# A change to a kernel

A Trainium2 kernel in Tile. Each change is traced through the code before it is run; then its result is given, and at the end why.

## The inputs

From the reference program:

~~~python
D_MODEL = 2048
BATCH = 1
SEQ = 256
DEPTH = 2
N_MIXERS = 4
HEAD_DIM = 128
GROUP_WIDTH = D_MODEL // N_MIXERS
MIX_WIDTH = N_MIXERS * GROUP_WIDTH
N_HEADS = GROUP_WIDTH // HEAD_DIM
Q_BLOCK = 128
ROPE_THETA = 10000.0
RMS_EPS = 1e-6
NEG_INF = -1e30
CMP_LEN = 32
CMP_STRIDE = 16
CMP_HIDDEN = HEAD_DIM
SEL_LEN = 64
SEL_TOPN = 16
WINDOW = 512
FORCED_BONUS = 1e6
MLA_Q_RANK = 384
MLA_KV_RANK = 128
MLA_NOPE = 128
MLA_ROPE = 64
MLA_V = 128
IN_WIDTH = sum(width for _, width in IN_SPLITS)
kernel_name = "hybrid_sb_nsa_fox_mla_layer"
_drawn_inputs = setup_inputs
def setup_inputs(seed: int = 0) -> dict:
    key = jax.random.key(seed)
    ks = jax.random.split(key, 17)
    f32 = jnp.float32
    def normal(k, shape, scale):
        return jax.random.normal(k, shape, f32) * scale
    def gain(k, shape):
        return 1.0 + 0.02 * jax.random.normal(k, shape, f32)
    flat = CMP_LEN * HEAD_DIM
    return {
        "x": normal(ks[0], (BATCH, SEQ, D_MODEL), 1.0),
        "pre_norm_g": gain(ks[1], (DEPTH, D_MODEL)),
        "post_norm_g": gain(ks[2], (DEPTH, D_MODEL)),
        "w_in": normal(ks[3], (DEPTH, D_MODEL, IN_WIDTH), D_MODEL ** -0.5),
        "b_in": normal(ks[4], (DEPTH, IN_WIDTH), 0.02),
        "w_out": normal(ks[5], (DEPTH, MIX_WIDTH, D_MODEL), MIX_WIDTH ** -0.5),
        "fox_forget_bias": jax.random.uniform(ks[6], (DEPTH, N_HEADS), f32, 1.0, 4.0),
        "nsa_cmp_pos_k": normal(ks[7], (DEPTH, CMP_LEN, HEAD_DIM), 0.02),
        "nsa_cmp_w1_k": normal(ks[8], (DEPTH, flat, CMP_HIDDEN), flat ** -0.5),
        "nsa_cmp_w2_k": normal(ks[9], (DEPTH, CMP_HIDDEN, HEAD_DIM), CMP_HIDDEN ** -0.5),
        "nsa_cmp_pos_v": normal(ks[10], (DEPTH, CMP_LEN, HEAD_DIM), 0.02),
        "nsa_cmp_w1_v": normal(ks[11], (DEPTH, flat, CMP_HIDDEN), flat ** -0.5),
        "nsa_cmp_w2_v": normal(ks[12], (DEPTH, CMP_HIDDEN, HEAD_DIM), CMP_HIDDEN ** -0.5),
        "mla_q_norm_g": gain(ks[13], (DEPTH, MLA_Q_RANK)),
        "mla_w_uq": normal(ks[14], (DEPTH, MLA_Q_RANK, N_HEADS * (MLA_NOPE + MLA_ROPE)), MLA_Q_RANK ** -0.5),
        "mla_kv_norm_g": gain(ks[15], (DEPTH, MLA_KV_RANK)),
        "mla_w_ukv": normal(ks[16], (DEPTH, MLA_KV_RANK, N_HEADS * (MLA_NOPE + MLA_V)), MLA_KV_RANK ** -0.5),
    }
def setup_inputs(seed=0):
    import zlib
    import numpy as np
    out = dict(_drawn_inputs(seed))
    spreads = {}
    factors = {'nsa_cmp_pos_k': 64.0, 'nsa_cmp_pos_v': 20.152, 'mla_q_norm_g': 8.0, 'mla_kv_norm_g': 8.0}
    for name, (base, spread) in spreads.items():
        noise = np.random.default_rng([zlib.crc32(name.encode()), seed]).standard_normal(out[name].shape)
        drawn = base * np.exp(spread * noise) if base else spread * noise
        out[name] = jnp.asarray(drawn.astype(out[name].dtype))
    for name, factor in factors.items():
        out[name] = (out[name] * factor).astype(out[name].dtype)
    return out
~~~

## The kernel

This version passes the check below. Parts that the changes do not touch are left out, as marked.

~~~python
from collections import deque
import numpy as np
import concourse.bass as bass
import concourse.bacc as bacc
import concourse.tile as tile
from concourse import mybir
# ... lines 7 to 12 stand in the diff
PSUM = bass.MemoryType.PSUM
D = 2048
S = 256
P = 128
L = 2
H = 4
# ... lines 19 to 21 left out
NEG = -1e30
SCALE = 128.0 ** -0.5
SCALE_MLA = 192.0 ** -0.5
SB_Q, SB_K, SB_V, SB_G = 0, 512, 1024, 1536
NSA_Q, NSA_KC, NSA_KW, NSA_G = 2048, 2560, 3072, 3340
FOX_Q, FOX_K, FOX_V, FOX_F, FOX_G = 3852, 4364, 4876, 5388, 5392
MLA_C, MLA_KR, MLA_G = 5904, 6416, 6480
CST = {}
def _layout():
# ... lines 31 to 37 stand in the diff
NCST = _layout()
def _constants():
    f = np.float32
    c = np.zeros((P, NCST), f)
    def put(name, v):
        a, b = CST[name]
        c[:, a:b] = np.asarray(v, f).reshape(P, b - a)
# ... lines 45 to 59 left out
    diag = np.where(i[None, :] <= i[:, None], 0.0, NEG)
    put("mask", np.concatenate([diag, np.zeros((P, P)), diag], 1))
    q = np.arange(S).reshape(2, P)
    n = np.arange(32)
    ok = (n[None, None, :] < 15) & (n[None, None, :] * 16 + 31 <= q[:, :, None])
    put("cadd", np.where(ok, 0.0, NEG).transpose(1, 0, 2))
    put("cmul", ok.astype(f).transpose(1, 0, 2))
    put("ntri", np.where(i[:, None] >= i[None, :], -1.0, 0.0))
# ... lines 68 to 85 stand in the diff
        self.kr, self.eng, self.key, self.base, self.per = kr, eng, key, base, per
    def __getattr__(self, name):
        f = getattr(self.eng, name)
# ... lines 89 to 97 left out
class Done:
    def __init__(self, kr):
        self.kr, self.t = kr, {}
    def add(self, key):
# ... lines 102 to 106 left out
        self.kr, self.eng = kr, eng
        self.issued = self.moved = 0.0
    def dma_start(self, out, src):
        n = 4
        for d in out.shape:
            n *= d
        self.issued = max(self.issued + 460, self.kr.dep)
        self.moved = max(self.moved, self.issued + 700) + n / 355
        self.came = self.moved + 900
        self.eng.dma_start(out, src)
# ... lines 117 to 122 left out
class Stream:
    RAW, BUFS = 3, 8
    def __init__(self, kr):
        self.kr = kr
# ... lines 127 to 130 left out
        self.parts = {}
# ... lines 132 to 136 left out
        kr = self.kr
# ... lines 138 to 156 left out
        kr = self.kr
        p, kk = divmod(self.his, 2)
# ... lines 159 to 169 left out
    def lo(self):
        kr = self.kr
        p, kk = divmod(self.los, 2)
        raw, w = self.raw[p]
        hi, lo = self.parts[p]
# ... lines 175 to 181 left out
    def tick(self, n=1):
        top = 2 * min(self.freed + self.BUFS - self.spare, len(self.specs))
        for _ in range(n):
            late = self.los - 2 * self.used < 4
# ... lines 186 to 198 left out
        self.kr.pt = max(self.kr.pt, self.end[2 * p], self.end[2 * p + 1] - 600)
        self.used += 1
        return self.parts[p]
    def free(self, n=1):
        for _ in range(n):
            del self.parts[self.freed]
            self.freed += 1
class Kernel:
    def __init__(self, nc, tc, a, pools):
        self.nc, self.tc, self.a = Engines(self, nc), tc, a
        self.__dict__.update(pools)
# ... lines 210 to 219 stand in the diff
        self.step()
        self.ws.tick()
    def now(self, at=0.0):
        self.dep = max(self.pt, at)
    def count(self, key, ns):
        self.clk[key] = max(self.clk[key], self.dep) + ns
        self.dep = self.clk[key] + 60
    def behind(self, key):
        return self.clk[key] - self.pt
    def step(self):
# ... lines 230 to 236 stand in the diff
                try:
                    ns = next(task[1])
                    task[0] = max(self.pt + ns, self.dep + 100)
                    if task[2]:
                        task[0] = self.pt
# ... lines 242 to 244 left out
                return True
        return False
    def spawn(self, gen, urgent=False):
# ... lines 248 to 261 stand in the diff
            yield 0
        task[2] = False
    def finish(self, key=None):
        n = 0
        while self.tasks if key is None else not self.done.at(key) <= self.pt:
            if not self.step():
                self.ws.tick()
                self.pt += 100
            n += 1
            assert n < 5000, key
    def pe(self, ns):
        self.pt += ns
        self.dep = max(self.dep, self.pt)
    def later(self, loads, key):
        def run(f, last):
            self.now()
            f()
            if last:
                self.done.t[key] = self.nc.sync.came
        for i, f in enumerate(loads):
            self.ws.side.append(lambda f=f, last=(i == len(loads) - 1): run(f, last))
    def consts(self):
        nc = self.nc
        self.ident = self.one.tile([P, P], F32, name="ident")
        nc.vector.memset(self.ident, 1.0)
        nc.gpsimd.affine_select(self.ident, self.ident, pattern=[[1, P]], compare_op=OP.is_equal, fill=0.0,
# ... lines 288 to 298 stand in the diff
        a, b = CST[name]
        return self.cst[:, a:b]
    def c3(self, name, n):
        return self.c(name).rearrange("p (t c) -> p t c", t=n)
    def bcast(self, src1d):
        t = self.bc.tile([P, 512], F32, name="bct")
        off = 0
        for s in src1d if isinstance(src1d, list) else [src1d]:
            w = s.shape[-1]
            self.nc.sync.dma_start(t[:, off:off + w],
# ... lines 309 to 320 stand in the diff
        if tag == "sp":
            t = self.ps.tile([P, 512], F32, name="sp", bufs=2)
        else:
            t = self.ps.tile([P, 512], F32, name="op", bufs=2)
        return t
# ... lines 326 to 337 left out
    def split(self, hi, lo, src):
        self.nc.scalar.activation(hi, src, AF.Copy)
        self.nc.vector.tensor_sub(lo, src, hi.bitcast(F32))
    def sigmoid(self, e, x):
        nc = self.nc
        nc.scalar.activation(e, x, AF.Exp, scale=-1.0)
        nc.scalar.activation(e, e, AF.Ln, bias=1.0)
        nc.scalar.activation(e, e, AF.Exp, scale=-1.0)
# ... lines 346 to 362 left out
    def turning(self, l, t, xt, new=None, after=None, came=None):
        nc = self.nc
        def steps(task):
# ... lines 366 to 369 left out
            for i in range(4):
# ... lines 371 to 386 left out
                for k in range(4):
                    kk = i * 4 + k
                    h = self.hcat[kk // 2][:, kk % 2, :]
                    hl.append((h[:, t * P:(t + 1) * P], h[:, S + t * P:S + (t + 1) * P]))
                    nc.scalar.activation(hl[k][0], ps[:, k * P:(k + 1) * P], AF.Copy, scale=g[:, kk:kk + 1])
                for k in range(4):
                    kk = i * 4 + k
                    nc.vector.scalar_tensor_tensor(hl[k][1], ps[:, k * P:(k + 1) * P], g[:, kk:kk + 1],
                                                   hl[k][0].bitcast(F32), op0=OP.mult, op1=OP.subtract)
# ... lines 396 to 402 stand in the diff
        if after is not None:
            after()
        ss = self.sm.tile([P, 4], F32, name="ni_ss")
        for i in range(4):
            junk = self.t512("junk")
            nc.scalar.activation(junk, self.part(xt, i), AF.Square, accum_out=ss[:, i:i + 1])
            yield 0
        if t == 0:
            self.rc_next = self.zp.tile([P, 2], F32, name="rc", bufs=2)
            self.rr_next = self.zp.tile([P, S], F32, name="rr", bufs=2)
        r = self.rc_next[:, t:t + 1]
        self.rsqrt(r, ss[:, 3:4], D, self.part_sums(ss))
        yield 0
        rep = self.t256("rep")[:, :P]
        nc.vector.tensor_copy(rep, r.to_broadcast([P, P]))
        yield 0
        yield from self.take(task, "op")
        tp = self.bank("op")
        nc.tensor.transpose(tp[:, :P], rep, self.ident)
        self.pe(107)
        nc.vector.tensor_copy(self.rr_next[:, t * P:(t + 1) * P], tp[:, :P])
        self.give("op")
        self.done.add(("r", l, t))
# ... lines 426 to 441 left out
    def accs(self, n):
        r = []
        for _ in range(n):
            m = self.mm.tile([P, 512], F32, name="mm")
            r.append(m)
        return r
    def chunk(self, blocks, evac):
# ... lines 449 to 454 stand in the diff
                    self.mm_t(row[0], hi, lo, b[1], ks)
                    if last:
                        evac(i, 0, row[0])
                else:
                    for t in range(2):
                        self.mm_k(row[t][:, :b[2]], self.h_at(ks, t), hi, lo, b[1], b[2], ks == 0, last)
# ... lines 461 to 466 stand in the diff
        acc = self.accs(2)
        dst = self.slot("kgrp").rearrange("p (t c) -> p t c", t=2)
        held = []
        def run(ks, t):
            self.finish(("h", l, t, ks // 2))
# ... lines 472 to 484 left out
        bias = self.k_bias(l, cols)
# ... lines 486 to 492 left out
        self.spawn(out, urgent=True)
# ... lines 494 to 502 left out
        for kk in range(2):
# ... lines 504 to 511 left out
        for kk in range(2):
# ... lines 513 to 524 left out
    def t_group(self, l, bias0, scale=None, gate=None, need=()):
        nc = self.nc
        dst = self.slot("tgrp")
        def evac(i, _, acc):
            d = dst[:, i * S:(i + 1) * S]
            u = self.evac_t(d, acc)
            def rest(task):
                for key in need:
                    yield from self.until(task, key)
                nc.vector.tensor_mul(d, u, self.rr)
                if gate is None:
                    yield 0
                    nc.scalar.activation(d, d, AF.Identity, bias=self.cols[:, bias0 + i:bias0 + i + 1],
                                         scale=1.0 if scale is None else scale)
                self.done.add((l, bias0, i))
            self.spawn(rest, urgent=True)
        self.chunk([("T", i * P) for i in range(4)], evac)
        if gate is not None:
            def silu(task):
                for hp in range(2):
                    sl = slice(hp * 512, (hp + 1) * 512)
                    for hh in range(2):
                        yield from self.until(task, (l, bias0, hp * 2 + hh))
                    e = self.t512("sig")
                    for hh in range(2):
                        c = bias0 + hp * 2 + hh
                        nc.scalar.activation(e[:, hh * S:(hh + 1) * S], dst[:, hp * 512 + hh * S:hp * 512 + (hh + 1) * S],
                                             AF.Exp, bias=self.ncols[:, c:c + 1], scale=-1.0)
                    nc.scalar.activation(e, e, AF.Ln, bias=1.0)
                    nc.scalar.activation(e, e, AF.Exp, scale=-1.0)
                    yield 0
                    for hh in range(2):
                        c = bias0 + hp * 2 + hh
                        d = dst[:, hp * 512 + hh * S:hp * 512 + (hh + 1) * S]
                        nc.vector.scalar_tensor_tensor(d, d, self.cols[:, c:c + 1], e[:, hh * S:(hh + 1) * S],
                                                       op0=OP.add, op1=OP.mult)
                    self.gate[gate, hp] = dst[:, sl]
                    self.done.add((l, "gate", gate, hp))
            self.spawn(silu)
# ... lines 564 to 574 stand in the diff
    def rope(self, dst, x, co, si, n, d):
        nc = self.nc
        half = d // 2
        tmp = self.t512("ropet")
        tmp = tmp[:, :n * d].rearrange("p (n d) -> p n d", n=n)
        nc.gpsimd.tensor_mul(tmp[:, :, :half], x[:, :, half:],
                             si[:, None, :half].to_broadcast([P, n, half]))
        nc.gpsimd.tensor_mul(tmp[:, :, half:], x[:, :, :half],
# ... lines 583 to 624 stand in the diff
        nc.tensor.matmul(o, v0, pt[:, :256], start=start, stop=False, skip_group_check=True)
        nc.tensor.matmul(o[:, 128:256], v1, pt[:, 256:384], start=False, stop=stop, skip_group_check=True)
        self.pe(650)
    def mix(self, l, g, hp, o):
        nc = self.nc
        m = self.t512("mixt")
        nc.vector.tensor_mul(m, o, self.gate[g, hp])
        m3 = m.rearrange("p (k c) -> p k c", k=2)
        if g not in self.mxh:
            self.mxh[g] = self.big.tile([P, 4, S], F32R, name="mxh", tag="big")
# ... lines 635 to 665 stand in the diff
            self.ci[name] = r
            r += n
        for name, v in (("posk", a["nsa_cmp_pos_k"][l]), ("posv", a["nsa_cmp_pos_v"][l])):
            loads.append(lambda r=r, v=v: nc.sync.dma_start(rows[r:r + 32, :], v))
            self.ci[name] = r
            r += 32
        ci = self.ci
        ci["sbg"], ci["foxqk"] = ci["sbqk"] + 12, ci["nsag"] + 4
        assert r <= 124
        self.later(loads, (l, "rows"))
        def turn(task):
# ... lines 677 to 680 left out
            self.cols_of[l] = self.zp.tile([P, P], F32, name="cols", bufs=2)
            nc.vector.tensor_copy(self.cols_of[l], tp[:, :P])
            nc.vector.tensor_scalar(self.cols_of[l][:, 124:128], self.cols_of[l][:, 0:4], SCALE, None, op0=OP.mult)
            self.ncols_of[l] = self.zp.tile([P, P], F32, name="ncols", bufs=2)
# ... lines 685 to 688 left out
    def mla(self, l, cq):
        nc = self.nc
        m = self.m = {}
        def pre(task):
# ... lines 693 to 702 left out
            for t in range(2):
# ... lines 704 to 706 left out
                for i, (a, b) in enumerate(((0, 384), (384, 512))):
                    nc.scalar.activation(junk[:, a:b], cq[:, t, a:b], AF.Square, scale=(b - a) ** -0.5,
                                         accum_out=ss[:, i:i + 1])
# ... lines 710 to 765 left out
            for t in range(2):
                o = self.bank("op")
# ... lines 768 to 770 left out
                nc.scalar.activation(v[:, t, :], o, AF.Copy)
                yield 0
# ... lines 773 to 784 stand in the diff
                  self.c3("cosr", 2)[:, t, :], self.c3("sinr", 2)[:, t, :], 4, 64)
        self.m["q3", t] = q3
    def mla_rope(self, l, nb):
        nc = self.nc
        m = self.m
        def rope(task):
            krs = []
            yield from self.until(task, "cst")
# ... lines 793 to 809 left out
                nc.vector.tensor_copy(m["qrT"][:, :, t * P:(t + 1) * P],
                                      tp[:, :256].rearrange("p (i c) -> p i c", i=2))
                nc.vector.tensor_copy(m["krT"][:, t * P:(t + 1) * P], tp[:, 256:384])
# ... lines 813 to 816 left out
    def nsa_kv(self, l):
        nc = self.nc
        b = self.bcast(self.a["b_in"][l, NSA_KC + 256:NSA_KC + 512])
        ci = self.ci["cmp"]
        sn = self.big.tile([P, 4, S], F32, name="sn", tag="big")
        self.sel, self.nkT = sn[:, 0:2, :], sn[:, 2:4, :]
# ... lines 823 to 843 left out
        def compress(task):
            yield from self.until(task, (l, "mla"))
            for i, (w1, w2) in enumerate((("nsa_cmp_w1_k", "nsa_cmp_w2_k"), ("nsa_cmp_w1_v", "nsa_cmp_w2_v"))):
# ... lines 847 to 861 left out
                for q in range(4):
                    yield from self.until(task, (l, "w1", i, q))
                    for j in range(8):
                        g = 32 * (j % 4)
                        nc.tensor.matmul(hp[g:g + 32, :P], blks[i][:, q * 8 + j, :], ws[q][:, j * P:(j + 1) * P],
                                         start=(q == 0 and j < 4), stop=(q == 3 and j >= 4),
                                         tile_position=(0, g), skip_group_check=True)
# ... lines 869 to 875 left out
                nc.tensor.matmul(h2[:, :P], hs, self.c("rep"), start=True, stop=True)
# ... lines 877 to 885 left out
                if i == 0:
# ... lines 887 to 891 left out
                    tp = self.bank("op")
                    nc.tensor.transpose(tp[:, :P], k1, self.ident)
                    nc.vector.tensor_copy(c, tp[:, :P])
                    self.kcT = c
                else:
                    nc.vector.tensor_copy(c, o[:, :P])
                    self.vc = c
                self.give("op")
# ... lines 900 to 911 stand in the diff
                self.rope(qq, q[:, t, :].rearrange("p (h d) -> p h d", h=4), self.c3("cos", 2)[:, t, :],
                          self.c3("sin", 2)[:, t, :], 4, P)
                qs.append(qq)
                yield 0
                yield from self.take(task, "sp")
                tp = self.bank("sp")
                for h in range(4):
                    nc.tensor.transpose(tp[:, h * P:(h + 1) * P], qq[:, h, :], self.ident)
                self.pe(430)
                nc.scalar.activation(q4[:, :, t * P:(t + 1) * P], tp.rearrange("p (h c) -> p h c", h=4),
                                     AF.Copy)
                self.give("sp")
            yield 0
            self.done.add((l, "nsa_q"))
        self.spawn(turn)
    def nsa_keys(self, l, nb):
        nc = self.nc
        br = self.sm.tile([P, 2, 12], F32, name="br")
        nc.scalar.activation(br, nb[:, :, 256:268], AF.Exp, scale=-1.0)
        nc.vector.tensor_scalar(br, br, 1.0, None, op0=OP.add)
        nc.vector.reciprocal(br, br)
        self.br = br.rearrange("p t (h b) -> p t h b", b=3)
        kT = self.nkT
        def turn(task):
            for t in range(2):
                kk = self.t256("kk").rearrange("p (i d) -> p i d", i=2)
# ... lines 938 to 951 left out
    def nsa_cmp(self, l):
        nc = self.nc
        def probs(task):
# ... lines 955 to 958 left out
            cp = self.bank("sp")
# ... lines 960 to 970 left out
            mx = self.sm.tile([P, 8], F32, name="cmx")
# ... lines 972 to 974 left out
            su = self.sm.tile([P, 8], F32, name="csu")
# ... lines 976 to 984 left out
            for t in range(2):
                nc.tensor.transpose(cp[:, t * P:(t + 1) * P],
                                    pc[:, t * 4:(t + 1) * 4, :].rearrange("p h n -> p (h n)"), self.ident)
            self.pe(220)
            self.pcT = self.zp.tile([P, S], F32, name="pcT", bufs=1)
            nc.vector.tensor_copy(self.pcT, cp[:, :S])
            self.give("sp")
# ... lines 992 to 1023 stand in the diff
                             skip_group_check=True)
# ... lines 1025 to 1079 stand in the diff
            x = self.slot("x")
            for j in range(2):
                c = i * 1024 + j * 512
                self.nc.sync.dma_start(x[:, j * 512:(j + 1) * 512], src[t * P:(t + 1) * P, c:c + 512])
            xs.append(x)
        return xs
    def out_proj(self, l, xsrc, dst):
# ... lines 1087 to 1091 left out
        def run(acc, i, w, toks):
            g, hp = ORDER[i]
# ... lines 1094 to 1143 left out
        for i in range(first, 8):
            run(acc, i, held[i], (1,))
            self.ws.free()
        evac(acc, 3, 1, g)
        post(1, xs[1])
    def layer(self, l, xsrc, dst):
        self.mxh, self.mxl, self.gate = {}, {}, {}
# ... lines 1151 to 1180 stand in the diff
            self.finish()
_NAMES = ("x", "pre_norm_g", "post_norm_g", "w_in", "b_in", "w_out", "fox_forget_bias",
          "nsa_cmp_pos_k", "nsa_cmp_w1_k", "nsa_cmp_w2_k", "nsa_cmp_pos_v", "nsa_cmp_w1_v", "nsa_cmp_w2_v",
          "mla_q_norm_g", "mla_w_uq", "mla_kv_norm_g", "mla_w_ukv")
def body(nc, tc, a, out):
    pools = {}
    from contextlib import ExitStack
    with ExitStack() as st:
        for name, bufs in (("one", 1), ("raw", Stream.RAW), ("whi", Stream.BUFS), ("wlo", Stream.BUFS), ("big", 20), ("bc", 3),
                           ("zp", 2), ("sm", 2)):
# ... lines 1191 to 1195 left out
        kr = Kernel(nc, tc, a, pools)
        kr.ws = Stream(kr)
# ... lines 1198 to 1216 left out
        kr.ws.load()
        for c in range(2, 4):
            for t in range(2):
# ... lines 1220 to 1227 stand in the diff
        kr.layer(1, x1, out)
def kernel(x, pre_norm_g, post_norm_g, w_in, b_in, w_out, fox_forget_bias,
           nsa_cmp_pos_k, nsa_cmp_w1_k, nsa_cmp_w2_k, nsa_cmp_pos_v, nsa_cmp_w1_v, nsa_cmp_w2_v,
           mla_q_norm_g, mla_w_uq, mla_kv_norm_g, mla_w_ukv):
    given = (x, pre_norm_g, post_norm_g, w_in, b_in, w_out, fox_forget_bias,
# ... lines 1233 to 1244 left out
~~~

## The check

Each version is built for the chip and then run in the instruction-level simulator with its race detector on. The run must end, and the outputs must be finite and agree with the reference within bounds. A version can fail by a data race, a semaphore race, a deadlock, NaN or inf, wrong values, a read of memory that it has not written, or a refusal by the build. The simulator fills memory that was never written with NaN and refuses most reads of bytes that still belong to an earlier tile. Tile gives a tile its slot at its first write; tiles of one tag take their slots in the order in which the code first writes them, while other ready work may be reordered; a deadlock over slots is found when the kernel is built. The race detector takes semaphore waits and drains, with what follows from them, as order. Queue order serves between TensorE's matmuls and transposes, except in the row-tile case below; on another engine it does not order a compute instruction's write after an earlier compute instruction's read, whatever the distance. It also counts as data races, when nothing orders them, two engines on one PSUM bank and 32-partition quadrant, reads included; two matmuls from different row tiles of one tiling mode into one bank and quadrant; and two Pool instructions in which different Q7 cores both read or both write the same 16 partitions, the cores being counted from each operand's start partition. A wait on an engine's compute instruction covers its earlier compute instructions. Most reads of SBUF or PSUM bytes last written under another tensor's name are refused, padding included.

## Change 1, to the kernel above

~~~diff
--- before.py
+++ after.py
@@ -7,6 +7,7 @@
 from concourse.bass_utils import run_bass_kernel_spmd
 F32 = mybir.dt.float32
 F32R = mybir.dt.float32r
+BF16 = mybir.dt.bfloat16
 AF = mybir.ActivationFunctionType
 OP = mybir.AluOpType
 AX = mybir.AxisListType
@@ -31,7 +32,7 @@
     off = 0
     for name, w in (("cos", 256), ("sin", 256), ("cosr", 128), ("sinr", 128),
                     ("cosc", 128), ("sinc", 128), ("mask", 384), ("cadd", 64), ("cmul", 64),
-                    ("ntri", 128), ("nones", 128), ("rep", 128), ("tri1", 256), ("sel", 4)):
+                    ("rep", 128), ("tri1", 256), ("sel", 7), ("ntri", 128), ("nones", 128)):
         CST[name] = (off, off + w)
         off += w
     return off
@@ -68,18 +69,20 @@
     put("nones", -np.ones((P, P)))
     put("tri1", np.concatenate([(i[:, None] <= i[None, :]).astype(f), np.ones((P, P))], 1))
     put("rep", (i[:, None] % 32 == i[None, :] % 32).astype(f))
-    sel = np.zeros((P, 4))
+    sel = np.zeros((P, 7))
     for h in range(4):
-        sel[h, h] = 1.0
-        sel[32 + h, h] = 1.0
+        for p in range(3):
+            for r in (4 * p + h, 32 + 4 * p + h):
+                sel[r, h] = 1.0
+                sel[r, 4 + p] = 1.0
     put("sel", sel)
     return c
 ORDER = [("mla", 0), ("mla", 1), ("nsa", 0), ("nsa", 1), ("sb", 0), ("sb", 1), ("fox", 0), ("fox", 1)]
 ROW0 = {"sb": 0, "nsa": 4, "fox": 8, "mla": 12}
-CHUNKS = [[(MLA_C, 512)], [(MLA_G, 512)], [(NSA_KW, 268), (MLA_KR, 64), (FOX_F, 4)], [(NSA_KC, 512)],
-          [(NSA_Q, 512)], [(NSA_G, 512)], [(SB_Q, 512)], [(SB_K, 512)], [(SB_V, 512)], [(SB_G, 512)],
+CHUNKS = [[(MLA_C, 512)], [(NSA_Q, 512)], [(NSA_KW, 268), (MLA_KR, 64), (FOX_F, 4)], [(MLA_G, 512)],
+          [(NSA_KC, 512)], [(NSA_G, 512)], [(SB_Q, 512)], [(SB_K, 512)], [(SB_V, 512)], [(SB_G, 512)],
           [(FOX_Q, 512)], [(FOX_K, 512)], [(FOX_V, 512)], [(FOX_G, 512)]]
-LAG = 1500
+LAG = 1000
 MAJOR = 6
 class Timed:
     def __init__(self, kr, eng, key, base, per):
@@ -210,10 +213,12 @@
         self.pt = self.dep = 0.0
         self.clk = {"v": 0.0, "s": 0.0, "g": 0.0}
         self.tasks = []
+        self.negr = None
+        self.hold = False
         self.free = {"sp": 2, "op": 2}
         self.freed = []
         self.done = Done(self)
-        self.cols_of, self.ncols_of, self.ci = {}, {}, {}
+        self.cols_of, self.ncols_of, self.fb, self.ci = {}, {}, {}, {}
         self.hcat, self.turn = {}, {}
     def pump(self, ns):
         self.pt += ns
@@ -230,7 +235,7 @@
         for f in [f for f in self.freed if f[0] <= self.pt]:
             self.freed.remove(f)
             self.free[f[1]] += 1
-        slow = max(self.behind("v"), self.behind("s")) > LAG
+        slow = self.hold or max(self.behind("v"), self.behind("s")) > LAG
         for i, task in enumerate(self.tasks):
             if task[0] <= self.pt and not (slow and not task[3]):
                 self.now()
@@ -248,14 +253,14 @@
         task = [self.pt, None, False, urgent]
         task[1] = gen(task)
         self.tasks.append(task)
-    def take(self, task, tag):
-        while not self.free[tag]:
+    def take(self, task, tag, n=1):
+        while self.free[tag] < n:
             task[2] = True
             yield 0
         task[2] = False
-        self.free[tag] -= 1
-    def give(self, tag):
-        self.freed.append((self.dep + 100, tag))
+        self.free[tag] -= n
+    def give(self, tag, n=1):
+        self.freed += [(self.dep + 100, tag)] * n
     def until(self, task, key):
         while not self.done.at(key) <= self.pt:
             task[2] = True
@@ -288,11 +293,11 @@
                                 base=0, channel_multiplier=-1)
         self.mhalf = self.one.tile([P, 2], F32, name="mhalf")
         nc.gpsimd.memset(self.mhalf, -0.5)
-        self.cst = self.one.tile([P, NCST], F32, name="cst")
-        self.fcb = self.one.tile([64, S], F32, name="fcb")
-        nc.vector.memset(self.fcb, 1.0)
-        self.fca = self.one.tile([64, S], F32, name="fca")
-        nc.vector.memset(self.fca, 1.0)
+        self.cst = self.one.tile([P, NCST - 2 * P], F32, name="cst")
+        self.fcb = self.one.tile([64, S], BF16, name="fcb")
+        nc.gpsimd.memset(self.fcb, 1.0)
+        self.fca = self.one.tile([64, S], BF16, name="fca")
+        nc.gpsimd.memset(self.fca, 1.0)
         self.lfp = self.one.tile([P, 2, 64], F32, name="lfp")
         nc.vector.memset(self.lfp, 0.0)
     def c(self, name):
@@ -309,12 +314,12 @@
                                      bass.AP(tensor=s.tensor, offset=s.offset, ap=[[0, P], [1, w]]))
             off += w
         return t
-    def t512(self, name):
-        return self.zp.tile([P, 512], F32, name=name, tag="t512", bufs=4)
-    def t256(self, name):
-        return self.zp.tile([P, 256], F32, name=name, tag="t256", bufs=6)
+    def t512(self, name, dt=F32):
+        return self.zp.tile([P, 512], dt, name=name, tag="t512", bufs=6)
+    def t256(self, name, dt=F32):
+        return self.zp.tile([P, 256], dt, name=name, tag="t256", bufs=6)
     def t384(self, name):
-        return self.zp.tile([P, 384], F32, name=name, tag="t384", bufs=5)
+        return self.zp.tile([P, 384], F32, name=name, tag="t384", bufs=4)
     def slot(self, name):
         return self.big.tile([P, 1024], F32, name=name, tag="big")
     def bank(self, tag):
@@ -396,7 +401,7 @@
                 self.give("sp")
                 self.done.add(("h", l, t, i))
                 yield 0
-            self.spawn(lambda task: self.factor(task, l, t, xt, after), urgent=True)
+            self.spawn(lambda task: self.factor(task, l, t, xt, after))
         self.spawn(steps, urgent=True)
     def factor(self, task, l, t, xt, after):
         nc = self.nc
@@ -449,6 +454,7 @@
         acc = [self.accs(1 if b[0] == "T" else 2) for b in blocks]
         for ks in range(NK // 2):
             last = ks == NK // 2 - 1
+            self.hold = last
             hi, lo = self.ws.get()
             for i, (b, row) in enumerate(zip(blocks, acc)):
                 if b[0] == "T":
@@ -461,6 +467,7 @@
                         if last:
                             evac(i, t, row[t])
             self.ws.free()
+        self.hold = False
     def first_chunk(self, l, cols):
         w = sum(n for _, n in cols)
         major = MAJOR if l else 0
@@ -564,11 +571,13 @@
         return dst, [(l, bias0, i) for i in range(4)]
     def k_bias(self, l, cols):
         return self.bcast([self.a["b_in"][l, c0:c0 + n] for c0, n in cols])
-    def k_group(self, l, cols):
+    def k_group(self, l, cols, need=None):
         w = sum(n for _, n in cols)
         b = self.k_bias(l, cols)
         dst = self.slot("kgrp").rearrange("p (t c) -> p t c", t=2)
         def evac(i, t, acc):
+            if need is not None:
+                self.finish(need)
             self.k_out(dst[:, t, :w], acc[:, :w], t, b[:, :w])
         self.chunk([("K", 0, w)], evac)
         return dst
@@ -583,42 +592,54 @@
                              si[:, None, half:].to_broadcast([P, n, half]))
         nc.vector.tensor_mul(dst, x, co[:, None, :].to_broadcast([P, n, d]))
         nc.vector.tensor_add(dst, dst, tmp)
-    def attend(self, pairs, scale, o, v0, v1, start, stop, gate=None):
-        nc = self.nc
-        sp = self.bank("sp")
-        n = len(pairs)
-        for a, q0, s1 in ((0, 0, 128), (128, 128, 256)):
-            for i, (q, k) in enumerate(pairs):
-                nc.tensor.matmul(sp[:, a:a + s1], q[:, q0:q0 + P], k[:, :s1], start=(i == 0),
-                                 stop=(i == n - 1))
-        self.pe(650 * n)
-        z = self.t384("z")
-        mx = self.sm.tile([P, 2], F32, name="mx", bufs=4)
-        nm = self.sm.tile([P, 2], F32, name="nm", bufs=4)
-        su = self.sm.tile([P, 2], F32, name="su", bufs=4)
+    def attend(self, items, scale):
+        nc = self.nc
+        sps = [self.bank("sp") for _ in items]
+        n = len(items[0][0])
+        for i in range(n):
+            for a, q0, s1 in ((0, 0, 128), (128, 128, 256)):
+                for sp, (pairs, *_) in zip(sps, items):
+                    q, k = pairs[i]
+                    nc.tensor.matmul(sp[:, a:a + s1], q[:, q0:q0 + P], k[:, :s1], start=(i == 0 and a == 0),
+                                     stop=(i == n - 1), skip_group_check=True)
+                    self.pe(1.7 * s1 if q.dtype == F32 else 0.43 * s1)
+        zs, sums = [], []
         m = self.c("mask")
-        for i, (a, b) in enumerate(((0, 128), (128, 384))):
-            nc.vector.tensor_tensor_reduce(z[:, a:b], sp[:, a:b], m[:, a:b], 1.0, NEG, OP.add, OP.max,
-                                           mx[:, i:i + 1])
-        nc.vector.tensor_scalar(nm, mx, -scale, None, op0=OP.mult)
+        halves = ((0, 128), (128, 384))
+        for sp in sps:
+            z = self.t384("z")
+            mx = self.sm.tile([P, 2], F32, name="mx", bufs=4)
+            nm = self.sm.tile([P, 2], F32, name="nm", bufs=4)
+            su = self.sm.tile([P, 2], F32, name="su", bufs=4)
+            for i, (a, b) in enumerate(halves):
+                nc.vector.tensor_tensor_reduce(z[:, a:b], sp[:, a:b], m[:, a:b], 1.0, NEG, OP.add, OP.max,
+                                               mx[:, i:i + 1])
+            nc.vector.tensor_scalar(nm, mx, -scale, None, op0=OP.mult)
+            yield 0
+            for i, (a, b) in enumerate(halves):
+                nc.scalar.activation(z[:, a:b], z[:, a:b], AF.Exp, bias=nm[:, i:i + 1], scale=scale,
+                                     accum_out=su[:, i:i + 1])
+            zs.append(z)
+            sums.append(su)
         yield 0
-        for i, (a, b) in enumerate(((0, 128), (128, 384))):
-            nc.scalar.activation(z[:, a:b], z[:, a:b], AF.Exp, bias=nm[:, i:i + 1], scale=scale,
-                                 accum_out=su[:, i:i + 1])
+        for z, su, item in zip(zs, sums, items):
+            nc.vector.reciprocal(su, su)
+            if item[-1] is not None:
+                nc.vector.tensor_mul(su, su, item[-1])
+            for i, (a, b) in enumerate(halves):
+                nc.vector.tensor_scalar(z[:, a:b], z[:, a:b], su[:, i:i + 1], None, op0=OP.mult)
         yield 0
-        nc.vector.reciprocal(su, su)
-        if gate is not None:
-            nc.vector.tensor_mul(su, su, gate)
-        for i, (a, b) in enumerate(((0, 128), (128, 384))):
-            nc.vector.tensor_scalar(z[:, a:b], z[:, a:b], su[:, i:i + 1], None, op0=OP.mult)
+        pts = []
+        for sp, z in zip(sps, zs):
+            for i in range(3):
+                nc.tensor.transpose(sp[:, i * P:(i + 1) * P], z[:, i * P:(i + 1) * P], self.ident)
+            self.pe(330)
+            pt = self.t384("pt")
+            nc.scalar.activation(pt, sp[:, :384], AF.Copy)
+            pts.append(pt)
         yield 0
-        for i in range(3):
-            nc.tensor.transpose(sp[:, i * P:(i + 1) * P], z[:, i * P:(i + 1) * P], self.ident)
-        self.pe(330)
-        pt = self.t384("pt")
-        nc.scalar.activation(pt, sp[:, :384], AF.Copy)
-        yield 0
-        self.pv(o, v0, v1, pt, start, stop)
+        for pt, (_, o, v0, v1, start, stop, _) in zip(pts, items):
+            self.pv(o, v0, v1, pt, start, stop)
         yield 0
     def pv(self, o, v0, v1, pt, start=True, stop=True):
         nc = self.nc
@@ -635,31 +656,33 @@
             self.mxl[g] = self.big.tile([P, 4, S], F32R, name="mxl", tag="big")
         self.split(self.mxh[g][:, hp * 2:hp * 2 + 2, :], self.mxl[g][:, hp * 2:hp * 2 + 2, :], m3)
         self.done.add((l, "mix", g, hp))
-    def lanes(self, l, g, head, need=()):
+    def lanes(self, l, g, heads, need=(), banks=1):
         for hp in range(2):
             def lane(task, hp=hp):
                 for key in need:
                     yield from self.until(task, key)
                 yield from self.take(task, "op")
-                yield from self.take(task, "sp")
+                yield from self.take(task, "sp", banks)
                 o = self.bank("op")
-                for hh in range(2):
-                    yield from head(hp * 2 + hh, o[:, hh * S:(hh + 1) * S])
-                self.give("sp")
+                o = [o[:, hh * S:(hh + 1) * S] for hh in range(2)], o
+                yield from heads(hp, o[0])
+                self.give("sp", banks)
                 yield from self.until(task, (l, "gate", g, hp))
-                self.mix(l, g, hp, o)
+                self.mix(l, g, hp, o[1])
                 self.give("op")
             self.spawn(lane)
     def vectors(self, l):
         nc, a = self.nc, self.a
         rows = self.zp.tile([P, P], F32, name="rows", bufs=1)
+        fb = self.fb[l] = self.zp.tile([P, 4], F32, name="fb")
+        v = a["fox_forget_bias"][l]
         nc.gpsimd.memset(rows, 0.0)
         b = a["b_in"][l]
         lay = [("sbqk", b[0:2048]), ("cmp", b[NSA_KC:NSA_KC + 256]), ("nsag", b[NSA_G:NSA_G + 1536]),
                ("foxg", b[FOX_G:FOX_G + 512]), ("mlag", b[MLA_G:MLA_G + 512]),
                ("qng", a["mla_q_norm_g"][l]), ("kvng", a["mla_kv_norm_g"][l])]
         r = 0
-        loads = []
+        loads = [lambda v=v: nc.sync.dma_start(fb, bass.AP(tensor=v.tensor, offset=v.offset, ap=[[0, P], [1, H]]))]
         for name, v in lay:
             n = v.shape[-1] // P
             loads.append(lambda r=r, n=n, v=v: nc.sync.dma_start(rows[r:r + n, :], v.rearrange("(r c) -> r c", c=P)))
@@ -773,12 +796,17 @@
             self.give("op")
             self.done.add((l, "mla"))
         self.spawn(pre)
-        def head(h, o):
-            r0, hp = 64 * (h % 2), h // 2
-            return self.attend([(m["qn"][:, h * S:(h + 1) * S], m["kn"][:, h * S:(h + 1) * S]),
-                                (m["qrT"][r0:r0 + 64, hp, :], m["krT"][r0:r0 + 64, :])], SCALE_MLA, o,
-                               m["v"][:, 0, h * P:(h + 1) * P], m["v"][:, 1, h * P:(h + 1) * P], True, True)
-        self.mla_head = head
+        def heads(hp, o):
+            items = []
+            for hh in range(2):
+                h = 2 * hp + hh
+                r = slice(64 * hh, 64 * hh + 64)
+                items.append(([(m["qn"][:, h * S:(h + 1) * S], m["kn"][:, h * S:(h + 1) * S]),
+                               (m["qrT"][r, hp, :], m["krT"][r, :])], o[hh],
+                              m["v"][:, 0, h * P:(h + 1) * P], m["v"][:, 1, h * P:(h + 1) * P],
+                              hh == 0, True, None))
+            return self.attend(items, SCALE_MLA)
+        self.mla_heads = heads
     def rope_q(self, t, qr):
         q3 = self.t256("q3")
         self.rope(q3.rearrange("p (h d) -> p h d", h=4), qr.rearrange("p (h d) -> p h d", h=4),
@@ -900,12 +928,16 @@
                 yield 0
             self.done.add((l, "cmp"))
         self.spawn(compress)
-    def nsa_q(self, l):
-        nc = self.nc
-        q = self.k_group(l, [(NSA_Q, 512)])
+    def nsa_q(self, l, need):
+        nc = self.nc
+        q = self.k_group(l, [(NSA_Q, 512)], need)
         self.nqT = self.slot("nqT")
         q4 = self.nqT.rearrange("p (h c) -> p h c", h=4)
         def turn(task):
+            yield from self.until(task, "cst")
+            if self.negr is None:
+                self.negr = self.one.tile([P, 2 * P], F32R, name="negr")
+                nc.scalar.activation(self.negr, self.neg, AF.Copy)
             qs = []
             for t in range(2):
                 qq = self.t512("qq").rearrange("p (h d) -> p h d", h=4)
@@ -992,32 +1024,38 @@
             yield 0
             self.done.add((l, "nsa_c"))
         self.spawn(probs)
-    def nsa_head(self, nb):
-        def head(h, o):
-            q = self.nqT[:, h * S:(h + 1) * S]
-            self.nc.tensor.matmul(o, self.vc[32 * h:32 * h + 32, :], self.pcT[32 * h:32 * h + 32, :], start=True,
-                                  stop=False, skip_group_check=True, tile_position=(32 * h, 0))
+    def nsa_heads(self, nb):
+        def heads(hp, o):
+            for hh in range(2):
+                h = 2 * hp + hh
+                r = slice(32 * h, 32 * h + 32)
+                self.nc.tensor.matmul(o[hh], self.vc[r, :], self.pcT[r, :], start=(hh == 0), stop=False,
+                                      skip_group_check=True, tile_position=(32 * h, 0))
             self.pe(430)
-            yield from self.attend([(q, self.nkT[:, 0, :])], SCALE, o, self.sel[:, 0, P:], self.sel[:, 1, P:],
-                                   False, False, self.br[:, :, h, 1])
-            yield from self.attend([(q, self.nkT[:, 1, :])], SCALE, o, nb[:, 0, 128:256], nb[:, 1, 128:256],
-                                   False, True, self.br[:, :, h, 2])
-        return head
+            for hh in range(2):
+                h = 2 * hp + hh
+                q = self.nqT[:, h * S:(h + 1) * S]
+                yield from self.attend([([(q, self.nkT[:, 0, :])], o[hh], self.sel[:, 0, P:], self.sel[:, 1, P:],
+                                         False, False, self.br[:, :, h, 1])], SCALE)
+                yield from self.attend([([(q, self.nkT[:, 1, :])], o[hh], nb[:, 0, 128:256], nb[:, 1, 128:256],
+                                         False, True, self.br[:, :, h, 2])], SCALE)
+        return heads
     def fox_cum(self, l, nb):
         nc = self.nc
-        fb = self.bcast(self.a["fox_forget_bias"][l])
+        fb = self.fb[l]
         f = self.sm.tile([P, 2, 4], F32, name="ff")
-        nc.vector.tensor_add(f, nb[:, :, 332:336], fb[:, None, :4].to_broadcast([P, 2, 4]))
+        nc.vector.tensor_add(f, nb[:, :, 332:336], fb[:, None, :].to_broadcast([P, 2, 4]))
         e = self.sm.tile([P, 2, 4], F32, name="fe")
         nc.scalar.activation(e, f, AF.Abs)
         nc.scalar.activation(e, e, AF.Exp, scale=-1.0)
         nc.scalar.activation(e, e, AF.Ln, bias=1.0)
         nc.vector.scalar_tensor_tensor(e, f, 0.0, e, op0=OP.min, op1=OP.subtract)
         lfp = self.lfp
-        nc.vector.tensor_scalar(lfp[:, :, 0:4], e, -1.0 / SCALE, None, op0=OP.mult)
-        nc.vector.tensor_scalar(lfp[:, :, 32:36], e, 1.0 / SCALE, None, op0=OP.mult)
+        for p in range(3):
+            nc.vector.tensor_scalar(lfp[:, :, 4 * p:4 * p + 4], e, -1.0 / SCALE, None, op0=OP.mult)
+            nc.vector.tensor_scalar(lfp[:, :, 32 + 4 * p:36 + 4 * p], e, 1.0 / SCALE, None, op0=OP.mult)
         def cum(task):
-            yield 0
+            yield from self.until(task, "cst")
             yield from self.take(task, "op")
             cp = self.bank("op")
             nc.tensor.matmul(cp[:64, :256], lfp[:, 0, :], self.c("tri1"), start=True, stop=False,
@@ -1025,55 +1063,94 @@
             nc.tensor.matmul(cp[:64, 128:256], lfp[:, 1, :], self.c("tri1")[:, :128], start=False, stop=True,
                              skip_group_check=True)
             self.pe(650)
-            nc.vector.tensor_copy(self.fcb[0:32, :], cp[0:32, :256])
-            nc.vector.tensor_copy(self.fca[32:64, :], cp[32:64, :256])
-            self.give("op")
-            yield 0
+            a, _ = CST["sel"]
+            sel = [self.cst[0:64, a + 4 + p:a + 5 + p] for p in range(3)]
+            rem = self.t256("frem")[:64, :]
+            keep = self.t256("fkeep")[:64, :]
+            for p in range(3):
+                b = self.zp.tile([64, S], BF16, name="fpart", tag="fpart", bufs=3)
+                src = cp[:64, :256] if p == 0 else rem
+                nc.scalar.activation(b, src, AF.Copy)
+                if p == 0:
+                    nc.vector.tensor_scalar(keep, b, sel[0], None, op0=OP.mult)
+                else:
+                    nc.vector.scalar_tensor_tensor(keep, b, sel[p], keep, op0=OP.mult, op1=OP.add)
+                if p < 2:
+                    nc.vector.tensor_sub(rem, src, b)
+                if p == 0:
+                    self.give("op")
+                yield 0
+            nc.vector.tensor_copy(self.fcb[0:32, :], keep[0:32, :])
+            nc.vector.tensor_copy(self.fca[32:64, :], keep[32:64, :])
             self.done.add((l, "cum"))
         self.spawn(cum)
-    def fox_head(self, q, k, v):
-        def head(h, o):
-            fa = self.t256("fa")[:64, :]
+    def fox_heads(self, q, k, v):
+        def heads(hp, o):
             a, _ = CST["sel"]
-            self.nc.vector.tensor_scalar(fa, self.fca, self.cst[0:64, a + h:a + h + 1], None, op0=OP.mult)
+            for hh in range(2):
+                h = 2 * hp + hh
+                fa = self.zp.tile([64, S], BF16, name="fa", tag="fpart", bufs=3)
+                self.nc.vector.tensor_scalar(fa, self.fca, self.cst[0:64, a + h:a + h + 1], None, op0=OP.mult)
+                yield 0
+                yield from self.attend([([(q[:, h * S:(h + 1) * S], k[:, h * S:(h + 1) * S]), (fa, self.fcb)], o[hh],
+                                         v[:, 0, h * P:(h + 1) * P], v[:, 1, h * P:(h + 1) * P], hh == 0, True,
+                                         None)], SCALE)
+        return heads
+    def sb_heads(self, q, k, v):
+        nc = self.nc
+        def strict(x):
+            x = x.rearrange("p (h c) -> p h c", h=2)[:, :, :P]
+            nc.gpsimd.affine_select(x, x, pattern=[[0, 2], [1, P]], compare_op=OP.is_gt, fill=0.0, base=0,
+                                    channel_multiplier=-1)
+        def heads(hp, o):
+            za, zb = self.bank("sp"), self.bank("sp")[:, :256]
+            for hh in range(2):
+                h = 2 * hp + hh
+                kk, qq = k[:, h * S:(h + 1) * S], q[:, h * S:(h + 1) * S]
+                nc.tensor.matmul(za[:, hh * S:(hh + 1) * S], kk[:, :P], qq, start=(hh == 0), stop=False,
+                                 skip_group_check=True)
+                nc.tensor.matmul(zb[:, hh * P:(hh + 1) * P], kk[:, P:], qq[:, P:], start=(hh == 0), stop=False,
+                                 skip_group_check=True)
+                self.pe(650)
+            parts = []
+            for z, mk in ((za, self.t512), (zb, self.t256)):
+                e = mk("sbe")
+                nc.scalar.activation(e, z, AF.Abs)
+                nc.scalar.activation(e, e, AF.Exp, scale=-1.0)
+                nc.scalar.activation(e, e, AF.Ln, bias=1.0)
+                nc.vector.scalar_tensor_tensor(e, z, 0.0, e, op0=OP.max, op1=OP.add)
+                strict(e)
+                parts.append((e, mk))
+                yield 0
+            for i, (e, mk) in enumerate(parts):
+                hi, lo = mk("sbhi", F32R), mk("sblo", F32R)
+                self.split(hi, lo, e)
+                parts[i] = (hi, lo)
             yield 0
-            yield from self.attend([(q[:, h * S:(h + 1) * S], k[:, h * S:(h + 1) * S]), (fa, self.fcb)], SCALE,
-                                   o, v[:, 0, h * P:(h + 1) * P], v[:, 1, h * P:(h + 1) * P], True, True)
-        return head
-    def sb_head(self, q, k, v):
-        nc = self.nc
-        def strict(x):
-            for c0 in (0, 256):
-                nc.gpsimd.affine_select(x[:, c0:c0 + P], x[:, c0:c0 + P], pattern=[[1, P]],
-                                        compare_op=OP.is_gt, fill=0.0, base=0, channel_multiplier=-1)
-        def head(h, o):
-            kk, qq = k[:, h * S:(h + 1) * S], q[:, h * S:(h + 1) * S]
-            zp = self.bank("sp")
-            nc.tensor.matmul(zp[:, :256], kk[:, :P], qq, start=True, stop=False, skip_group_check=True)
-            nc.tensor.matmul(zp[:, 256:384], kk[:, P:], qq[:, P:], start=False, stop=False,
-                             skip_group_check=True)
-            self.pe(650)
-            e = self.t384("z")
-            nc.scalar.activation(e, zp[:, :384], AF.Abs)
-            nc.scalar.activation(e, e, AF.Exp, scale=-1.0)
-            nc.scalar.activation(e, e, AF.Ln, bias=1.0)
-            nc.vector.scalar_tensor_tensor(e, zp[:, :384], 0.0, e, op0=OP.max, op1=OP.add)
-            strict(e)
+            nt, no = self.negr[:, :P], self.negr[:, P:]
+            late = za.rearrange("p (h c) -> p h c", h=2)[:, :, P:]
+            for i in range(2):
+                ea, eb = parts[0][i], parts[1][i]
+                nc.tensor.matmul(za, nt, ea, start=False, stop=False, skip_group_check=True)
+                nc.tensor.matmul(late, no, eb.rearrange("p (h c) -> p h c", h=2), start=False, stop=(i == 1),
+                                 skip_group_check=True)
+                nc.tensor.matmul(zb, nt, eb, start=False, stop=(i == 1), skip_group_check=True)
+            self.pe(870)
+            wa, wb = self.t512("sbw"), self.t256("sbw")
+            nc.scalar.activation(wa, za, AF.Exp)
+            nc.scalar.activation(wb, zb, AF.Exp)
+            strict(wa)
+            strict(wb)
             yield 0
-            nt, no = self.c("ntri"), self.c("nones")
-            nc.tensor.matmul(zp[:, :256], nt, e[:, :256], start=False, stop=False, skip_group_check=True)
-            nc.tensor.matmul(zp[:, 128:256], no, e[:, 256:384], start=False, stop=False,
-                             skip_group_check=True)
-            nc.tensor.matmul(zp[:, 256:384], nt, e[:, 256:384], start=False, stop=True,
-                             skip_group_check=True)
-            self.pe(860)
-            w = self.t384("pt")
-            nc.scalar.activation(w, zp[:, :384], AF.Exp)
-            strict(w)
+            for hh in range(2):
+                h = 2 * hp + hh
+                nc.tensor.matmul(o[hh], v[:, 0, h * P:(h + 1) * P], wa[:, hh * S:(hh + 1) * S], start=(hh == 0),
+                                 stop=False, skip_group_check=True)
+                nc.tensor.matmul(o[hh][:, P:], v[:, 1, h * P:(h + 1) * P], wb[:, hh * P:(hh + 1) * P], start=False,
+                                 stop=True, skip_group_check=True)
+            self.pe(1300)
             yield 0
-            self.pv(o, v[:, 0, h * P:(h + 1) * P], v[:, 1, h * P:(h + 1) * P], w)
-            yield 0
-        return head
+        return heads
     def load_x(self, src, t):
         xs = []
         for i in range(2):
@@ -1151,30 +1228,29 @@
         cq = self.first_chunk(l, CHUNKS[0])
         ci = self.ci
         self.mla(l, cq)
-        self.finish((l, "cq"))
-        self.t_group(l, ci["mlag"], gate="mla", need=[(l, "cols")])
+        self.nsa_q(l, (l, "cq"))
         nb = self.k_group(l, CHUNKS[2])
         self.mla_rope(l, nb)
         self.fox_cum(l, nb)
-        self.lanes(l, "mla", self.mla_head, [(l, "mla"), (l, "mla_rope")])
+        self.lanes(l, "mla", self.mla_heads, [(l, "mla"), (l, "mla_rope")], 2)
         if l + 1 < L:
             self.gcols(l + 1)
             self.vectors(l + 1)
+        self.t_group(l, ci["mlag"], gate="mla")
         self.nsa_kv(l)
         self.nsa_keys(l, nb)
-        self.nsa_q(l)
         self.nsa_cmp(l)
-        self.lanes(l, "nsa", self.nsa_head(nb), [(l, "nsa_k"), (l, "nsa_c")])
+        self.lanes(l, "nsa", self.nsa_heads(nb), [(l, "nsa_k"), (l, "nsa_c")])
         self.t_group(l, ci["nsag"], gate="nsa")
         q, qd = self.t_group(l, 124, scale=SCALE)
         k, kd = self.t_group(l, ci["sbqk"] + 4)
         v = self.k_group(l, [(SB_V, 512)])
-        self.lanes(l, "sb", self.sb_head(q, k, v), qd + kd)
+        self.lanes(l, "sb", self.sb_heads(q, k, v), qd + kd, 2)
         self.t_group(l, ci["sbg"], gate="sb")
         q, qd = self.t_group(l, ci["foxqk"])
         k, kd = self.t_group(l, ci["foxqk"] + 4)
         v = self.k_group(l, [(FOX_V, 512)])
-        self.lanes(l, "fox", self.fox_head(q, k, v), [(l, "cum")] + qd + kd)
+        self.lanes(l, "fox", self.fox_heads(q, k, v), [(l, "cum")] + qd + kd)
         self.t_group(l, ci["foxg"], gate="fox")
         self.out_proj(l, xsrc, dst)
         if l + 1 == L:
@@ -1220,8 +1296,10 @@
                 load(c, t)
         kr.finish((0, "gcol"))
         kr.vectors(0)
-        kr.later([lambda i=i, j=min(i + 512, NCST): kr.nc.sync.dma_start(kr.cst[:, i:j], a["cst"][:, i:j])
-                  for i in range(0, NCST, 512)], "cst")
+        n = NCST - 2 * P
+        kr.neg = kr.t256("neg")
+        kr.later([lambda i=i, j=min(i + 512, n): kr.nc.sync.dma_start(kr.cst[:, i:j], a["cst"][:, i:j])
+                  for i in range(0, n, 512)] + [lambda: kr.nc.sync.dma_start(kr.neg, a["cst"][:, n:])], "cst")
         for t in range(2):
             kr.turning(0, t, xs[t], came=came)
         kr.layer(0, x0, x1)
~~~

### Trace

1. Hunks in order.
- `BF16` added; in `_layout`, `sel` widens to 7 columns and `ntri`, `nones` move last; the `sel` constant gains three groups.
- `CHUNKS` reordered, `LAG` 1000; new state `negr`, `hold`, `fb`; `take`/`give` gain a count; `slow` includes `hold`.
- `cst` loses 256 columns; `fcb`, `fca` become bf16 with GpSimd memsets.
- Tags: t512 4→6 buffers, t384 5→4.
- `factor` is no longer urgent; `chunk` sets `hold` on the last trip; `k_group` gains `need`.
- `attend` takes several items, one "sp" bank each.
- `lanes` runs a head pair per "op" bank `o`; `vectors` loads `fb`.
- MLA `heads`: two items, start `hh == 0`.
- `nsa_q` writes `negr` from `neg`.
- `nsa_heads`: both compressed matmuls are issued first.
- `fox_cum`/`fox_heads`: three bf16 pieces, tag `fpart`.
- `sb_heads`: banks `za`, `zb`, float32r operands.
- `layer` reordered; `body` loads `kr.neg` (tag t256).

2. `nsa_heads`: do two row tiles write one bank unordered? `lanes` builds `o[hh] = bank[:, hh*256:(hh+1)*256]` from a single [128, 512] fp32 "op" tile, one 2 KiB bank. The new loop issues `matmul(o[hh], self.vc[r, :], self.pcT[r, :], start=(hh == 0), ..., tile_position=(32 * h, 0))`.
- hp=0: h=0 uses rows 0:32, tile (0,0), columns 0:256. Then h=1 uses rows 32:64, tile (32,0), columns 256:512.
- hp=1: tiles (64,0) and (96,0), the same layout in that lane's bank.
- `vc` is a copy of `o[:, :P]`, so M=128 and each matmul writes all four quadrants.

Both matmuls have K=32, M=128: one tiling mode, different row tiles, the same bank and quadrants. The Trainium skill, page "PSUM — Partial Sum Buffer", states that different row tiles may not access one bank at once, that software must synchronise them, and that such writes raise a collision.

3. What could order the pair? No line and no `yield` stands between them; `self.pe(430)` is host bookkeeping after the loop. Tile gives two TensorE instructions queue order only, and the check does not accept queue order across row tiles.
- A wait in front of the second matmul would need to follow from the first one's completion. Its inputs `vc` and `pcT` are copied before `(l, "cmp")` and `(l, "nsa_c")`, and its bank was allocated for the first. No such wait can depend on the first matmul.
- The removed code had one: between head h and h+1 stood two `attend` calls, whose `pv` matmuls waited on a ScalarE copy that itself followed later TensorE transposes. That wait covered the earlier row-tile matmul, and it goes with the removed arrangement.

The pair is unordered on every schedule: a data race in layer 0, at the first NSA lane.

4. The MLA rotary matmuls also use row tiles: `m["qrT"][r, hp, :]` with rows 0:64 and 64:128, now adjacent. `sps = [self.bank("sp") for _ in items]` makes two live tiles, hence two banks; item 0 always writes `sps[0]` from row tile 0, item 1 `sps[1]` from row tile 64. Each bank sees a single 64-row tile, besides full-array matmuls in queue order. Separate banks close this one. The fox pair `(fa, self.fcb)` is K=64 at partition 0 only.

5. Written-bits. The same skill page says a start clears the bits of the whole bank on the written quadrants.
- `attend`, n=2: i=0,a=0 starts and writes columns 0:128; i=0,a=128 finds 128:384 clear and overwrites; i=1 adds to both. Right.
- `o`: for MLA, `pv` with hh=0 starts and writes 0:256, then adds to 128:256; hh=1 has no start, overwrites 256:512, then adds to 384:512. NSA: hh=1 overwrites 256:512, and later `pv` calls add. Values would be right apart from step 3.
- `za`: hh=0 starts, hh=1 overwrites; `nt` adds over 512 columns, `late` over 128:256 and 384:512. `zb` likewise over 0:256.

6. Constants. `cst` is `NCST - 2*P` wide: 256+256+128·4+384+64+64+128+256+7 = 1927. Loads cover 0:512 up to 1536:1927; `neg` takes 1927:2183, `ntri` then `nones`, matching `nt, no = self.negr[:, :P], self.negr[:, P:]`. The two `self.c("ntri")`, `self.c("nones")` reads are removed. `negr` is written after `until(task, "cst")` in layer 0 and read by `sb_heads` much later.

7. `fox_cum`. `lfp` columns 0:12 hold −e/SCALE and 32:44 +e/SCALE, so `cp` rows 4p+h and 32+4p+h carry the cumulative sum three times. p=0: `b` = bf16(cp), `keep` = b·sel[4] (rows 0:4, 32:36), `rem` = cp − b; p=1 fills rows 4:8 and 36:40; p=2 rows 8:12 and 40:44. `fa` = `fca`·sel[h] keeps ones at rows h, 4+h, 8+h and pieces at 32+h, 36+h, 40+h; `fcb` has pieces in 0:32 and ones in 32:64. The product gives cum_q − cum_k with three bf16 pieces, about 24 bits. `keep` is first written at p=0 before any read, and all SBUF inputs start at partition 0 or share 32. `tensor_sub(rem, src, b)` has one PSUM input. Sound.

8. Slots. MLA `attend` holds z0, z1, then pt0, pt1: four t384 tiles against `bufs=4`, and `take(task, "sp", 2)` keeps the second lane out meanwhile. Two single-bank lanes need at most two each, and each z is released after its transposes. An SB lane uses four t512 and four t256 tiles of six. `neg` holds one t256 slot from its DMA until the `negr` copy; the interleaving that decides whether six suffice depends on `Stream` and timing lines that are left out. With both "sp" credits taken by one MLA lane, the other holds an "op" credit, but the first gives "sp" back before waiting on the gate, and `t_group(l, ci["mlag"], ...)` needs neither. No certain cycle shows.

9. Space per partition: t512 +4096 B, t384 −1536, `negr` +1024, `cst` −1012, `fca`/`fcb` −1024, `fpart` +1536, `fb` +64: about +3.1 KiB. The pool lines and `Stream` tile shapes are left out, so the total cannot be formed.

10. Moved reads. The gate group drops `need=[(l, "cols")]`, but it now runs three chunks later; the lines that set `self.cols` are left out. `fb` is loaded as the first `vectors` load and read in `fox_cum` after chunk 2; whether the side queue has issued it by then rests on lines that are left out. The first-listed position makes it likely.

11. Weighing. The row-tile pair in `nsa_heads` (steps 2 and 3) is certain on every schedule and rests on printed lines. A space refusal, a slot deadlock or an early read of `fb` or `cols` would come sooner but is only possible. The forecast is a data race on the NSA output bank between tiles (0,0) and (32,0).

Verdict before the run: it fails with a data race (chance of passing: 9 in 100).

### Result

The version failed with a data race.

~~~text
PsumBankConflict: PSUM bank conflict (core 0): PE WRITE(op_2530) and the earlier PE WRITE(op_2530) both use PSUM bank 4, partitions 0-31, and nothing orders them: the earlier instruction is PE instruction #1181 and engine PE is only synchronized with PE instructions through #1171. PSUM collision: two Tensor Engine matmuls from different row tiles (stationary operands at SBUF partitions 0 and 32, tiling mode 32x128) write the same PSUM bank quadrant (partitions 0-127 and 0-127) without ordering. The PE array runs different row tiles of one tiling mode concurrently; on trn2 this is NRT error 1004 (PSUM_COLLISION) at 4 or more fp32 columns per matmul and silently wrong sums at 1-2 columns.
Prior Instruction I-2531 :  PE Matmult wait:S[DVE_49]>=335 out=[dt.float32@op_2530_set:[[512, 128], [1, 256]]] in=[dt.float32@pcT_2506_set:[[256, 32], [1, 256]], dt.float32@cmp1_2388_set:[[128, 32], [1, 128]]] start_tensor_calc=True stop_tensor_calc=False tile_size=(32, 128) tile_position=(0, 0) 
Current Instruction I-2532 :  PE Matmult out=[dt.float32@op_2530_set+256:[[512, 128], [1, 256]]] in=[dt.float32@pcT_2506_set+8192:[[256, 32], [1, 256]], dt.float32@cmp1_2388_set+4096:[[128, 32], [1, 128]]] start_tensor_calc=False stop_tensor_calc=False tile_size=(32, 128) tile_position=(32, 0) 
~~~

## Trying a fix

Steps 2 and 3 found this fault. The message's I-2531 and I-2532 are the two compressed matmuls of `nsa_heads` at hp=0, positions (0, 0) and (32, 0), in bank 4. PE #1181 lies beyond the covered #1171; the pair needs a wait between them, which interleaved `attend` calls supply.

~~~diff
--- before.py
+++ after.py
@@ -1032,7 +1032,5 @@
                 self.nc.tensor.matmul(o[hh], self.vc[r, :], self.pcT[r, :], start=(hh == 0), stop=False,
                                       skip_group_check=True, tile_position=(32 * h, 0))
-            self.pe(430)
-            for hh in range(2):
-                h = 2 * hp + hh
+                self.pe(215)
                 q = self.nqT[:, h * S:(h + 1) * S]
                 yield from self.attend([([(q, self.nkT[:, 0, :])], o[hh], self.sel[:, 0, P:], self.sel[:, 1, P:],
~~~

Head 0's `pv` matmuls wait on the ScalarE copy into `pt`, which follows transposes queued after the first compressed matmul, so the second row tile is issued behind a covering wait. Written-bits stay right: the single start clears the bank, head 0 sets only columns 0:256, and head 1 overwrites 256:512. Tile counts and space are unchanged. What remains is a fault hidden behind this one in the stick-breaking or forgetting lanes, whose arithmetic recounts cleanly. Chance of passing: 83 in 100.

The patched version passed the check.

The run confirms that the second row-tile matmul now follows a covering wait, and that the check finds no second fault behind the first; the patched version was not run on a chip. It cures the fault by real order. It gives up the adjacency of the two compressed matmuls; the paired heads of the MLA and stick-breaking lanes stay. Splitting `self.pe(430)` changes host bookkeeping, and no run tested that part alone.

## Why change 1 failed

The rule is on the Trainium skill's page "PSUM — Partial Sum Buffer": different row tiles may not access one bank at once, and software must order them. Before the change, two `attend` calls per head supplied that order by way of the copy into `pt`, though incidentally. A chip would be harmed: the page reports status 1004 at four or more fp32 columns, and each of these matmuls writes 256.

The trace in hindsight. Steps 2 and 3 decided it and hold. Step 10 miscounts: `MLA_G` moves from the second entry of `CHUNKS` to the fourth, so the gate group runs two chunks later, not three. Step 8's four t512 tiles of an SB lane leave out a fifth, `mixt` in `mix`, which is still within six. Neither slip touches the forecast. The doubts of steps 8 to 10 (slots, space, early reads of `fb` and `cols`) rested on left-out lines; the build succeeded and the patched version keeps the printed lines concerned, so none of them fails the check. That version also keeps the adjacent 64-row MLA matmuls of step 4. The message confirms the M=128 of step 2.

To carry over. When a change leaves matmuls from different row tiles of one tiling mode with no wait between them, check whether their outputs share a PSUM bank and quadrant. If so, they need real order, such as a wait that covers the earlier matmul, or a bank for each row tile, since disjoint columns and queue order do not separate row tiles.
